# A change to a kernel

A Trainium2 kernel in raw Bass. Each change is traced through the code before it is run; then its result is given, and at the end why.

## The inputs

From the reference program:

~~~python
D_MODEL = 1024
BATCH = 1
SEQ = 512
DEPTH = 2
DEC_BATCH = 8
DEC_SEQ = 16
PAST_LEN = 256
CHUNK = 64
N_EVEN = (DEPTH + 1) // 2
N_ODD = DEPTH // 2
POOL_WINDOWS = (2, 4, 8, 16)
N_POOL_GROUPS = len(POOL_WINDOWS)
D_POOL = D_MODEL // 2
POOL_GROUP = D_POOL // N_POOL_GROUPS
POOL_HIST = max(POOL_WINDOWS) - 1
SG_CHUNK = 128
D_SG = D_MODEL // 2
SG_HEADS = 4
SG_HEAD = D_SG // SG_HEADS
D_IN_EVEN = D_POOL + 2 * D_SG
GLA_HEADS = 4
GLA_DK = D_MODEL // 2 // GLA_HEADS
GLA_DV = D_MODEL // GLA_HEADS
GLA_GATE_RANK = 16
GLA_TAU = 16.0
D_QK = GLA_HEADS * GLA_DK
D_V = GLA_HEADS * GLA_DV
D_IN_ODD = 2 * D_QK + 2 * D_V + GLA_GATE_RANK
D_FF = -(-8 * D_MODEL // (3 * 256)) * 256
EPS = 1e-6
kernel_name = "streaming_pool_sgmlp_gla_hybrid_step"
_drawn_inputs = setup_inputs
def setup_inputs(seed: int = 0) -> dict:
    key = jax.random.key(seed)
    ks = jax.random.split(key, 32)
    nrm = lambda k, shape, s: jax.random.normal(k, shape, jnp.float32) * s
    gain = lambda k, shape: 1.0 + 0.05 * jax.random.normal(k, shape, jnp.float32)
    return {
        'x_prompt': nrm(ks[0], (BATCH, SEQ, D_MODEL), 1.0),
        'x_sample': nrm(ks[1], (DEC_BATCH, DEC_SEQ, D_MODEL), 1.0),
        'state_pool': nrm(ks[2], (N_EVEN, DEC_BATCH, POOL_HIST, D_POOL), 1.0),
        'state_gla': nrm(ks[3], (N_ODD, DEC_BATCH, GLA_HEADS, GLA_DK, GLA_DV), 1.0),
        'pre_mix_g': gain(ks[4], (DEPTH, D_MODEL)),
        'post_mix_g': gain(ks[5], (DEPTH, D_MODEL)),
        'pre_ffn_g': gain(ks[6], (DEPTH, D_MODEL)),
        'post_ffn_g': gain(ks[7], (DEPTH, D_MODEL)),
        'w_in_even': nrm(ks[8], (N_EVEN, D_MODEL, D_IN_EVEN), D_MODEL ** -0.5),
        'w_pool': nrm(ks[9], (N_EVEN, N_POOL_GROUPS, POOL_GROUP, POOL_GROUP), POOL_GROUP ** -0.5),
        'pool_scale': 1.0 + 0.1 * jax.random.normal(ks[10], (N_EVEN, D_POOL), jnp.float32),
        'ln_v_g': gain(ks[11], (N_EVEN, D_SG)),
        'ln_v_b': nrm(ks[12], (N_EVEN, D_SG), 0.02),
        'w_s': nrm(ks[13], (N_EVEN, SG_HEADS, SG_CHUNK, SG_CHUNK), SG_CHUNK ** -0.5),
        'b_s': 1.0 + 0.1 * jax.random.normal(ks[14], (N_EVEN, SG_HEADS, SG_CHUNK), jnp.float32),
        'w_out_even': nrm(ks[15], (N_EVEN, D_POOL + D_SG, D_MODEL), (D_POOL + D_SG) ** -0.5),
        'w_in_odd': nrm(ks[16], (N_ODD, D_MODEL, D_IN_ODD), D_MODEL ** -0.5),
        'w_gate2': nrm(ks[17], (N_ODD, GLA_GATE_RANK, D_QK), GLA_GATE_RANK ** -0.5),
        'b_gate': 1.0 + 0.1 * jax.random.normal(ks[18], (N_ODD, D_QK), jnp.float32),
        'g_onorm': gain(ks[19], (N_ODD, D_V)),
        'w_out_odd': nrm(ks[20], (N_ODD, D_V, D_MODEL), D_V ** -0.5),
        'w_ffn_gate': nrm(ks[21], (DEPTH, D_MODEL, D_FF), D_MODEL ** -0.5),
        'w_ffn_up': nrm(ks[22], (DEPTH, D_MODEL, D_FF), D_MODEL ** -0.5),
        'w_ffn_down': nrm(ks[23], (DEPTH, D_FF, D_MODEL), D_FF ** -0.5),
    }
def setup_inputs(seed=0):
    import zlib
    import numpy as np
    out = dict(_drawn_inputs(seed))
    spreads = {}
    factors = {'ln_v_b': 2.879}
    for name, (base, spread) in spreads.items():
        noise = np.random.default_rng([zlib.crc32(name.encode()), seed]).standard_normal(out[name].shape)
        drawn = base * np.exp(spread * noise) if base else spread * noise
        out[name] = __import__('jax').numpy.asarray(drawn.astype(out[name].dtype))
    for name, factor in factors.items():
        out[name] = (out[name] * factor).astype(out[name].dtype)
    return out
~~~

## The kernel

This version passes the check below. Parts that the changes do not touch are left out, as marked.

~~~python
from contextlib import ExitStack
import concourse.bass as bass
import numpy as np
from concourse import mybir
F32 = mybir.dt.float32
F32R = mybir.dt.float32r
U32 = mybir.dt.uint32
ACT = mybir.ActivationFunctionType
ALU = mybir.AluOpType
P = 128
D = 1024
KB = D // P
PROMPT, STREAMS, STEP = 512, 8, 16
T = PROMPT + STREAMS * STEP
TT = T // P
HALF = T // 2
# ... lines 17 to 19 left out
SG = 512
HEADS, DK, DV = 4, 128, 256
TAU = 16.0
CHUNK = 64
D_FF = 2816
UW = 2 * P
PAIRS = D_FF // UW
# ... lines 27 to 33 stand in the diff
for _pairs, _part in zip(BEFORE, PARTS):
    for _p in _pairs:
        FF_UNIT[_p] = 2 * len(FF_UNIT) + sum(n for _, n in FF_DOWN)
    FF_DOWN.append((2 * len(FF_UNIT) + sum(n for _, n in FF_DOWN), len(_part)))
# ... lines 38 to 47 left out
for _n, (_u, _units) in enumerate(FF_DOWN):
# ... lines 49 to 60 left out
    before = sum(p > pairs[-1] for pairs in BEFORE) * 4 if layer == 0 else 0
# ... lines 62 to 78 left out
SO_NORMED = [_NORMS.index(("kv", h)) + 1 for h in range(HEADS)]
O_NORMED = [_NORMS.index(("norm", t)) + 1 for t in range(PROMPT // P)]
TURNS = [tuple(n) for what, *n in CORE if what == "turn"]
def before(step, kind):
    return sum(what == kind for what, *_ in CORE[:CORE.index(step)])
def encoder(nc, a):
    with ExitStack() as ctx:
        base, end = nc.sbuf_base, nc.sbuf_usable_end
        base = (base + 63) // 64 * 64
        def at(name, offset, shape, dt=F32, parts=P):
            size = 4 * int(np.prod(shape))
            assert base + offset + size <= end, (name, base + offset + size, end)
            return nc.alloc_sbuf_tensor_at(name, [parts, *shape], dt, offset=base + offset)
        K20, K10, K5 = 20480, 10240, 5120
        o_x, o_xh, o_xl, o_y, o_hh, o_hl = (i * K20 for i in range(6))
# ... lines 94 to 99 left out
        o_gate = o_diag + 2560
        o_up = o_gate + K5
        o_late = o_up + K5
        o_const = o_late + K10
        x = at("x", o_x, [KB, T])
        xh = at("xh", o_xh, [KB, T], F32R)
        xl = at("xl", o_xl, [KB, T], F32R)
        y = at("y", o_y, [KB, T])
        hh = at("hh", o_hh, [4, T], F32R)
        hl = at("hl", o_hh + K10, [4, T], F32R)
# ... lines 110 to 112 left out
        rs = at("rs", o_rs, [T])
        sq = at("sq", o_sq, [2, T])
        acc = at("acc", o_acc, [2, T])
        gate = at("gate", o_gate, [2, T])
        up = at("up", o_up, [2, T])
# ... lines 118 to 122 left out
        xq = at("xq", o_x, [KB, T], F32R)
# ... lines 124 to 126 left out
        B11 = frames_block(4, o_late)
# ... lines 128 to 134 left out
        tri = cst[:, P:4 * P].rearrange("p (m t) -> p m t", m=3)
# ... lines 136 to 138 left out
        gains = at("gains", o_const + 2880, [ROWS])
        small = at("small", o_const + 3200, [130])
        elast = at("elast", o_const + 3744, [HEADS, 2 * STREAMS])
# ... lines 142 to 145 left out
        bend = small[:, 110:126]
        uT = at("uT", o_y, [4, T])
        v = at("v", o_y + K10, [TT, SG])
        xin = at("xin", o_y, [TT, D])
        junk = at("junk", o_hl + 6016, [D])
        xg = at("xg", o_hl + 6016 + 4 * D, [4, 4, P])
        AW = 16 + PROMPT + STREAMS * 32
# ... lines 153 to 157 left out
        wsT = at("wsT", o_late, [2, 4, P])
        wpool = at("wpool", o_late + 4096, [4, P])
        lng = at("lng", o_late + 6144, [SG])
        lnb = at("lnb", o_late + 8192, [SG])
        gv = at("gv", o_y, [TT, SG])
        zb = at("zb", o_y + K10, [2, T])
        bs = at("bs", o_gate + 4096, [2, 4 * P])
        hist = at("hist", o_sq, [SG])
        a_last = at("a_last", o_sq + 2048, [4, P])
        wsn = at("wsn", o_acc, [2, 4, P])
        a_out = at("a_out", o_acc, [2, SG])
# ... lines 169 to 185 stand in the diff
        att = at("att", o_sq, [3, 4 * P])
        qm = at("qm", o_sq + 6144, [HEADS, 2, P])
        S = [at("S0", o_gate, [HEADS, DV]), at("S1", o_gate + 4096, [HEADS, DV]), at("S2", o_x + 16384, [HEADS, DV])]
        km = (kend[:, 4], at("km_odd", o_diag, [SG])[:])
        yF = at("yF", o_y, [TT, D])
        xF = at("xF", o_xh, [TT, D])
        gF = at("gF", o_late, [D])
        yg = at("yg", o_xl, [TT, D])
        ps = ctx.enter_context(nc.psum_tensor("ps", [P, 8, 512], F32))
        flat = ps[:].rearrange("p b n -> p (b n)")
        def sem(name):
            return ctx.enter_context(nc.semaphore(name))
        w_loaded = [sem("w_loaded0"), sem("w_loaded1")]
        w_hi, w_lo, w_used = sem("w_hi"), sem("w_lo"), sem("w_used")
        acc_empty = sem("acc_empty")
# ... lines 201 to 223 left out
        silu_done, hid_done, hid_hi, hid_lo = sem("silu_done"), sem("hid_done"), sem("hid_hi"), sem("hid_lo")
        x_spilled, x_back, xn_done = sem("x_spilled"), sem("x_back"), sem("xn_done")
        t_sums, b_hi, b_ready = sem("t_sums"), sem("b_hi"), sem("b_ready")
        s_sums, raw_hi = sem("s_sums"), sem("raw_hi")
# ... lines 228 to 237 stand in the diff
        att_full, att_done, kv_full, s_done = sem("att_full"), sem("att_done"), sem("kv_full"), sem("s_done")
        o_full, skv_full, ss_done = sem("o_full"), sem("skv_full"), sem("ss_done")
        so_full, o_squared, o_ms, o_rstd, o_normed = (sem(n) for n in ("so_full", "o_squared", "o_ms", "o_rstd", "o_normed"))
        r_full_piece, r_scaled, r_silu, gated = (sem(n) for n in ("r_full_piece", "r_scaled", "r_silu", "gated"))
# ... lines 242 to 245 left out
        right_full, left_full = sem("right_full"), sem("left_full")
        y_gained, tile_ms, tile_rstd = sem("y_gained"), sem("tile_ms"), sem("tile_rstd")
        first_scaled, first_ready = sem("first_scaled"), sem("first_ready")
        out_ready, stores = sem("out_ready"), sem("stores")
# ... lines 250 to 256 stand in the diff
        SCORES_BANK, TURN_BANK, O_BANK, KV_BANK = 2, 3, 4, 6
        PRE0 = 0
        X0 = [(i, t) for i in range(2) for t in range(TT)]
# ... lines 260 to 269 left out
        def mixed_k(mv_, k):
            return mv_[0][:, k, 0:T] if k < 4 else mv_[1][:, k, :]
# ... lines 272 to 276 left out
        BOUNDS = (
            dict(n=0, gp=POST_MIX, gq=PRE_FFN, g=G_FF0, x=X_FF0, u=U_FF0),
            dict(n=1, gp=POST_FFN, gq=PRE_MIX + 8, g=G_QK, x=X_IN1, u=U_QK),
            dict(n=2, gp=POST_MIX + 8, gq=PRE_FFN + 8, g=G_FF1, x=X_FF1, u=U_FF1),
# ... lines 281 to 297 left out
        def span(b, n=T):
            return flat[:, 512 * b:512 * b + n]
        def halved(t):
            return t.rearrange("p (h n) -> p h n", h=2)
        def two(t, k):
            return t[:, bass.ds(k, 2), :].rearrange("p m (h n) -> p m h n", h=2)
        def rs_twice():
            return halved(rs[:]).unsqueeze(1).broadcast_to([P, 2, 2, HALF])
        def tile(t):
            return slice(t * P, (t + 1) * P)
# ... lines 308 to 357 left out
        def gain(row):
            return gains[:, row:row + 1]
# ... lines 360 to 373 left out
        def _(sp):
# ... lines 375 to 381 left out
            def load_ffn(layer):
                for n, part in enumerate(PARTS):
# ... lines 384 to 395 left out
            sp.dma_start(rows[0:ROWS, :], a["rows"]).then_inc(rows_loads, 16)
# ... lines 397 to 405 left out
            load(U_V + 1, a["w_in_even"][0, SG:, 4 * UW:], wait=False)
# ... lines 407 to 423 left out
            for sem_ in states_out:
                sp.wait_ge(sem_, 16 * HEADS // 2)
# ... lines 426 to 429 left out
            for t in range(TT):
                dst = a["y_prompt"][0, tile(t), :] if t < 4 else a["y_sample"].rearrange("b s d -> (b s) d")
                if t == TT - 1:
                    sp.wait_ge(out_ready, t + 1)
                    sp.dma_start(dst[:, 0:SG], yF[:, t, 0:SG]).then_inc(stores, 16)
# ... lines 435 to 440 left out
            for sem_ in states_out:
                sp.wait_ge(sem_, 16 * HEADS // 2)
            sp.wait_ge(prompt_out, 16)
        @block.tensor
        def _(pe):
# ... lines 446 to 739 left out
            pe.transpose(ps[:, 0, 0:ROWS], rows[0:ROWS, :], ident[0:ROWS, 0:ROWS]).then_inc(rows_full, 1)
# ... lines 741 to 749 left out
            vh, vl = views(U_V, 4, SG, 0, SG)
# ... lines 751 to 798 left out
            def pooled_products(i):
                gr, b = YA[i]
                pe.wait_ge(pooled_done, 2 * i + 2)
                pe.matmul(span(b)[:, 0:PROMPT], wpool[:, gr, :], winB[:, gr, 16:16 + PROMPT], start=True, stop=True)
                pe.matmul(span(b)[:, PROMPT:T], wpool[:, gr, :],
                          winB[:, gr, 16 + PROMPT:].rearrange("p (b s) -> p b s", s=32)[:, :, 16:], start=True, stop=True).then_inc(ya_full, 1)
            def gate_products(i):
                for h in range(2):
                    for t in range(TT):
                        last = pe.matmul(span(0, 2 * T)[:, T * h:T * (h + 1)][:, tile(t)], v[:, t, tile(2 * i + h)], wsT[:, int(t == 4), 2 * i + h, :], start=True, stop=True)
# ... lines 809 to 834 left out
            for gr in range(4):
                pe.transpose(ps[0:HIST, 4, tile(gr)], winA[:, gr, 1 + PROMPT:16 + PROMPT], ident)
# ... lines 837 to 871 left out
            pe.wait_ge(acc_empty, G_QKS[1] - 1)
            for m in range(2):
                if m == 1:
                    spread(pre_norm(1), norm_banks(G_QK)[2])
                for h in range(2):
                    last = part(views(U_QKS[1]), banks4(G_QKS[1]), xh, xl, m, h, range(KB), KB)
# ... lines 878 to 899 stand in the diff
                b = KT_BANK[h]
                if h < 3:
                    pe.wait_ge(vv_done, (5, 8, 10)[h])
# ... lines 903 to 906 left out
                for t in range(TT):
                    last = pe.transpose(span(b)[:, tile(t)], cum[:, h, tile(t)], ident)
                last.then_inc(kt_full, 1)
            def scores(t):
                if t == 4:
                    pe.wait_ge(kt_done, HEADS)
                    pe.wait_ge(km_done, HEADS)
                else:
                    pe.wait_ge(att_done, t + 1)
                for h in range(HEADS):
                    last = pe.matmul(ps[:, SCORES_BANK, tile(h)], qk[:, 4 + h, tile(t)], qk[:, h, tile(t)], start=True, stop=True)
                last.then_inc(att_full, 1)
            def kv_free(step):
                if before(step, "kv"):
                    pe.wait_ge(ss_done, 4 * before(step, "kv"))
                if before(step, "kvp"):
                    pe.wait_ge(s_done, before(step, "kvp"))
# ... lines 924 to 950 left out
            def keys_values(t, p):
# ... lines 952 to 954 left out
                for h in (2 * p, 2 * p + 1):
                    for odd in range(2):
                        rows_ = slice(CHUNK * odd, CHUNK * odd + CHUNK)
# ... lines 958 to 960 left out
            def frames_out(t):
                pe.wait_ge(att_done, t + 2)
                pe.wait_ge(o_normed, O_NORMED[t] - 1)
                for h in range(HEADS):
                    pe.matmul(span(O_BANK, D)[:, h * DV:(h + 1) * DV], att[:, t % 2, tile(h)], vv[:, t, h * DV:(h + 1) * DV],
                              start=(h % 2 == 0), stop=False, skip_group_check=True)
                pe.wait_ge(s_mid, 2 * t + 2)
                for h in range(HEADS):
                    for odd in range(2):
                        c = 2 * t + odd
                        out = span(O_BANK, D)[CHUNK * odd:CHUNK * odd + CHUNK, h * DV:(h + 1) * DV]
                        last = pe.matmul(out, qk[:, h, c * CHUNK:(c + 1) * CHUNK], state(c)[:, h, :], start=False, stop=True, skip_group_check=True)
                last.then_inc(o_full, 1)
            def r_piece(n):
                u, (m, h) = U_R + n // 4, divmod(n % 4, 2)
                if n < 2:
                    pe.wait_ge(vv_done, TT + n + 1)
# ... lines 978 to 981 left out
                for k in range(KB):
                    for i, (w, mv_) in enumerate(((vh, xh), (vh, xl), (vl, xh))):
# ... lines 984 to 1014 left out
            pe.wait_ge(o_normed, HEADS + 4)
# ... lines 1016 to 1026 left out
        def _(dve):
            steps = [0]
            def step(ins, n=1):
                steps[0] += n
                ins.then_inc(dve_step, 1)
                dve.wait_ge(dve_step, steps[0])
# ... lines 1033 to 1049 left out
            def norm_diag(n, r, eyes, out):
                dve.wait_ge(rstd_done, n + 1)
                shape = list(out.shape)
                dve.tensor_tensor(out, eyes.unsqueeze(1).broadcast_to(shape), r.unsqueeze(2).broadcast_to(shape), ALU.mult).then_inc(diag_done, 1)
# ... lines 1054 to 1061 left out
            def x_lo(B, i):
                dve.wait_ge(xh_done, B["x"] + i + 1)
                dve.scalar_tensor_tensor(half(xl, i), half(x, i), gain(B["gq"] + i % KB), f32(half(xh, i)), ALU.mult, ALU.subtract).then_inc(xl_done, 1)
# ... lines 1065 to 1289 left out
            def y_tile(t, cols, add, bank):
                dst = yF[:, t, cols]
                src = ps[:, bank, 0:cols.stop - cols.start]
                ins = dve.tensor_tensor(dst, dst, src, ALU.add) if add else dve.tensor_copy(dst, src)
# ... lines 1294 to 1371 left out
            dve.tensor_copy(gains[:], ps[:, 0, 0:ROWS]).then_inc(rows_done, 1)
# ... lines 1373 to 1376 left out
            def x0_gained(j):
# ... lines 1378 to 1381 left out
                dve.tensor_tensor(xg[:, j % 4], x0_half(j), gains[:, k:k + 4].unsqueeze(2).broadcast_to([P, 4, P]), ALU.mult).then_inc(xg_done, 1)
            def v0_low(n, wait, done):
                dve.wait_ge(wait, 1)
                cols = slice(2 * SG * n, 2 * SG * (n + 1))
# ... lines 1386 to 1405 left out
            def v_stats(t):
                m = mv[:, 2 * (t % 2):2 * (t % 2) + 2]
                dve.wait_ge(v_gelu, t + 1)
                step(dve.bn_stats(bn6, gv[:, t, :]))
                step(dve.bn_aggr(m, bn6))
                dve.tensor_scalar(vms[:, t % 2:t % 2 + 1], m[:, 1:2], EPS, None, ALU.add).then_inc(vms_done, 1)
            dve.wait_ge(small_loads, 16 * SMALL_LOADS)
            dve.tensor_copy(bs[:, 1, :].rearrange("p (h b s) -> p h b s", h=4, s=STEP),
                            bs[:, 0, :].rearrange("p (h t) -> p h t", h=4)[:, :, 0:STEP].unsqueeze(2).broadcast_to([P, 4, STREAMS, STEP]))
# ... lines 1415 to 1426 left out
            dve.tensor_copy(winA[:, :, 16 + PROMPT:].rearrange("p g (b s) -> p g b s", s=32)[:, :, :, 1:16],
                            ps[:, 5, :].rearrange("p (g n) -> p g n", g=4)[:, :, 0:STREAMS * HIST].rearrange("p g (b s) -> p g b s", s=HIST)).then_inc(hist_done, 1)
            for n in range(2):
                dve.wait_ge(ws_full, n + 1)
                dve.tensor_tensor(wsT[:, n], ps[:, 6 + n, :].rearrange("p (h t) -> p h t", h=4),
                                  tri[:, 2 * n:2 * n + 1, :].broadcast_to([P, 4, P]), ALU.mult).then_inc(ws_done, 1)
            dve.wait_ge(rs_done, 1)
            stream_r = rs[:, PROMPT:].rearrange("p (b s) -> p b s", s=STEP)
            def a_frames(i):
                dve.wait_ge(w_used, used(U_AU + i))
                src, g0, n = banks4(i), 2 - 2 * i, PROMPT - HALF
                out = winA[:, g0:g0 + 2, :]
                dve.tensor_tensor(out[:, :, 16:16 + HALF], src[:, :, 0, :], rs[:, 0:HALF].unsqueeze(1).broadcast_to([P, 2, HALF]), ALU.mult)
                dve.tensor_tensor(out[:, :, 16 + HALF:16 + PROMPT], src[:, :, 1, 0:n],
                                  rs[:, HALF:PROMPT].unsqueeze(1).broadcast_to([P, 2, n]), ALU.mult)
                for m in range(2):
                    last = dve.tensor_tensor(out[:, m, 16 + PROMPT:].rearrange("p (b s) -> p b s", s=32)[:, :, 16:],
                                             src[:, m, 1, n:].rearrange("p (b s) -> p b s", s=STEP), stream_r, ALU.mult)
                last.then_inc(acc_empty, 1)
            def pooled(gr):
                s, out, own, r = (winB, winC)[gr % 2][:, gr, :], winB[:, gr, :], winA[:, gr, :], 1.0 / WINDOWS[gr]
                dve.scalar_tensor_tensor(out[:, 16:16 + PROMPT], s[:, 16:16 + PROMPT], r, own[:, 16:16 + PROMPT], ALU.mult, ALU.subtract).then_inc(pooled_done, 1)
                s, out, own = (t_[:, 16 + PROMPT:].rearrange("p (b s) -> p b s", s=32)[:, :, 16:] for t_ in (s, out, own))
                dve.scalar_tensor_tensor(out, s, r, own, ALU.mult, ALU.subtract).then_inc(pooled_done, 1)
            def ya_low(i):
                gr, b = YA[i]
                dve.wait_ge(xh_done, X_OUT0 + i + 1)
                dve.scalar_tensor_tensor(yal[:, gr, 0:T], span(b), gain(POOL_SCALE + gr), f32(yah[:, gr, 0:T]), ALU.mult, ALU.subtract).then_inc(xl_done, 1)
            def biased(i, out):
                n = P * TT
                src = span(0, 2 * T).rearrange("p (h t n) -> p h t n", h=2, n=P)
# ... lines 1458 to 1460 left out
                dve.tensor_tensor(out[:, :, 0:4, :], src[:, :, 0:4, :], each.unsqueeze(2).broadcast_to([P, 2, 4, P]), ALU.add)
# ... lines 1462 to 1482 left out
            yb_sums = span(0, 2 * T).rearrange("p (h n) -> p h n", h=2)
            step(biased(0, yb_sums))
# ... lines 1485 to 1499 left out
            for j, u in enumerate(U_QKS):
                if j:
                    scaled(two(qk, 2 * j), u, G_QKS[j])
                    if j != 1:
                        lo(u + 2)
                else:
                    dve.wait_ge(acc_empty, G_QK + 1)
                    dve.tensor_tensor(two(qk, 0), two(qk, 0), rs_twice(), ALU.mult)
                    dve.wait_ge(w_used, used(U_G))
# ... lines 1509 to 1525 stand in the diff
                prompt = c[:, 0:PROMPT].rearrange("p (c s) -> p c s", s=CHUNK)
                each = c[:, PROMPT:].rearrange("p (b s) -> p b s", s=STEP)
                dve.tensor_copy(ends[:, 0, :].unsqueeze(2), prompt[:, :, CHUNK - 1:])
                dve.tensor_copy(ends[:, 1, :].unsqueeze(2), each[:, :, STEP - 1:]).then_inc(bend_done, 1)
                dve.wait_ge(bend_done, h + 1)
                dve.wait_ge(exps_done, h + 1)
                dve.tensor_tensor(prompt, ends[:, 0, :].unsqueeze(2).broadcast_to([P, 8, CHUNK]), prompt, ALU.subtract)
                dve.tensor_tensor(each, ends[:, 1, :].unsqueeze(2).broadcast_to([P, 8, STEP]), each, ALU.subtract).then_inc(dist_done, 1)
                dve.scalar_tensor_tensor(qk[:, h, :], qk[:, h, :], DK ** -0.5, eq[:], ALU.mult, ALU.mult)
                dve.wait_ge(dist_exp, h + 1)
                dve.tensor_tensor(c, c, qk[:, 4 + h, :], ALU.mult)
                dve.tensor_tensor(qk[:, 4 + h, :], qk[:, 4 + h, :], ek[:], ALU.mult).then_inc(head_done, 1)
# ... lines 1538 to 1540 left out
            def masked(n, slot, mask):
                dve.wait_ge(att_full, n + 1)
                dve.copy_predicated(att[:, slot, :].rearrange("p (h t) -> p h t", h=HEADS),
                                    tri[:, mask:mask + 1, :].bitcast(U32).broadcast_to([P, HEADS, P]),
                                    ps[:, SCORES_BANK, :].rearrange("p (h t) -> p h t", h=HEADS)).then_inc(att_done, 1)
            def normed(t, heads):
# ... lines 1547 to 1553 left out
                for h in heads:
                    src = span(O_BANK, D)[:, h * DV:(h + 1) * DV] if len(heads) > 1 else ps[:, SO_BANK[h % 2], 0:DV]
# ... lines 1556 to 1561 left out
            for what, *n in CORE:
                if what == "ends":
                    h, = n
                    dve.wait_ge(kt_full, h + 1)
                    for i in range(2):
                        last = dve.tensor_scalar(km[i][:, tile(h)], span(KT_BANK[h])[:, tile(4)], par[:, i:i + 1], None, ALU.mult)
# ... lines 1568 to 1578 left out
                elif what == "kv":
# ... lines 1580 to 1582 left out
                    for q in (2 * i, 2 * i + 1):
                        dve.wait_ge(skv_full, 4 * h + q + 1)
                        for odd in range(2):
                            b = 2 * q + odd
                            dve.scalar_tensor_tensor(Ss[:, h % 2, b, :], Ss[:, h % 2, b, :], elast[:, h, STREAMS + b:STREAMS + b + 1],
# ... lines 1588 to 1590 left out
                elif what == "kvp":
# ... lines 1592 to 1598 left out
                    for odd in range(2):
# ... lines 1600 to 1602 left out
                        for h in (2 * p, 2 * p + 1):
                            last = dve.scalar_tensor_tensor(state(c + 1)[:, h, :], state(c)[:, h, :], elast[:, h, c:c + 1],
# ... lines 1605 to 1608 left out
                elif what == "norm":
                    normed(n[0], list(range(HEADS)))
# ... lines 1611 to 1621 left out
                elif what == "gate":
# ... lines 1623 to 1625 left out
                    dve.scalar_tensor_tensor(rg[:, k, :], qk[:, k, :], gain(O_NORM + k), rg[:, k, :], ALU.mult, ALU.mult).then_inc(gated, 1)
# ... lines 1627 to 1635 left out
        def _(act):
# ... lines 1637 to 1640 left out
            def hi(u):
                hi_wait(u)
                act.activation(wsh[:, u % 2, :], flat_stage(u), ACT.Copy).then_inc(w_hi, 1)
            def hi_first(u):
                hi_wait(u)
                act.activation(wsh[:, u % 2, 0:2 * SG], flat_stage(u)[:, 0:2 * SG], ACT.Copy)
            def hi_second(u):
                act.activation(wsh[:, u % 2, 2 * SG:], flat_stage(u)[:, 2 * SG:], ACT.Copy).then_inc(w_hi, 1)
            def raw_first(u):
                hi_wait(u)
                act.activation(wbh[u % 2][:, 0:2, :].rearrange("p b (k c) -> p (b k) c", c=P),
                               flat_stage(u).rearrange("p (k c) -> p k c", c=UW)[:, :, 0:P], ACT.Copy)
            def raw_second(u):
                act.activation(of_four(wbh[u % 2][:, 2, :]), blocks(u)[3], ACT.Copy).then_inc(raw_hi, 1)
# ... lines 1655 to 1657 left out
            def sums_second(u, n):
                act.wait_ge(s_sums, 4 * n + 4)
                act.activation(wsh[:, u % 2, 2 * SG:], wsum[:, 2:4, :].rearrange("p i c -> p (i c)"), ACT.Copy).then_inc(w_hi, 1)
# ... lines 1661 to 1678 left out
            def hi_ahead(B):
# ... lines 1680 to 1682 left out
                act.activation(dst, src, ACT.Copy).then_inc(w_hi if B["n"] == 1 else ahead_hi, 1)
            def rs_copy(n, b):
                act.wait_ge(r_full, n + 1)
                act.activation(halved(rs[:]), ps[:, b:b + 2, 0:HALF], ACT.Copy).then_inc(rs_done, 1)
            def boundary(B, u):
                n, squared = B["n"], 0
                for i in range(PIECES):
                    wait_x_added(act, n, i)
                    act.activation(half(xh, i), half(x, i), ACT.Copy, scale=gain(B["gq"] + i % KB)).then_inc(xh_done, 1)
# ... lines 1692 to 1706 left out
                if n == 1:
                    act.wait_ge(w_used, used(u))
                    act.activation(two(qk, 0), banks4(G_QK), ACT.Copy).then_inc(acc_empty, 1)
                    hi(u + 2)
                else:
                    act.activation(wh[:, (u + 1) % 2, :, P:], blocks_of(u + 1, 1), ACT.Copy).then_inc(w_hi, 1)
# ... lines 1713 to 1715 left out
                    act.activation(two(gate, 0), banks4(B["g"]), ACT.Copy).then_inc(acc_empty, 1)
                    hi(u + 2)
                rs_copy(pre_norm(n), norm_banks(B["g"])[2] if n == 1 else first_banks(B))
            def product_out(dst, g, i, n, full):
                act.wait_ge(prod_full, 6 * n + full)
                act.activation(dst, acc_bank(g, i), ACT.Copy).then_inc(prod_out, 1)
# ... lines 1722 to 1737 left out
            def hid_high(layer, p):
                i = SLOT[p]
                act.activation(hh[:, 2 * i:2 * i + 2, :], up[:], ACT.Copy).then_inc(hid_hi, 1)
            def frames_hi(b, src):
                act.activation(b[0], src, ACT.Copy).then_inc(b_hi, 1)
# ... lines 1743 to 1808 left out
            def first_columns(t):
                act.wait_ge(tile_rstd, t + 1)
                act.wait_ge(y_gained, t + 1)
                act.activation(yF[:, t, 0:UW], yg[:, t, 0:UW], ACT.Copy, scale=rstd[:, t:t + 1]).then_inc(first_scaled, 1)
            def last_ffn():
# ... lines 1814 to 1822 left out
                def x_copy(t):
                    act.wait_ge(xF_full, t + 1)
                    act.activation(xF[:, t, :], span(tile_bank(1, 0), D), ACT.Copy).then_inc(xF_done, 1)
# ... lines 1826 to 1845 left out
                act.dma_start(a["y_sample"].rearrange("b s d -> (b s) d")[:, SG:], yF[:, 4, SG:]).then_inc(stores, 16)
            for t in range(2):
                act.dma_start(xin[:, t, 0:SG], a["x_prompt"][0, tile(t), 0:SG]).then_inc(x_load[t], 16)
            act.wait_ge(x_load[0], 16)
            act.dma_start(stage[:, 0, 2 * SG:].rearrange("p (k c) -> p k c", c=SG),
                          a["w_in_even"][0, 2 * P:4 * P, 4 * UW:].rearrange("(k p) c -> p k c", p=P)).then_inc(v1_load, 16)
            def x0_high(j):
                act.wait_ge(xg_done, j + 1)
                act.activation(x0_frames(xh, j), xg[:, j % 4], ACT.Copy).then_inc(x0_hi, 1)
            def x0_copy(j):
                act.wait_ge(x0_full, j + 1)
                act.activation(x0_frames(x, j), x0_half(j), ACT.Copy).then_inc(x0_done, 1)
            def v0_high(n, wait, done):
                act.wait_ge(wait, 16)
                cols = slice(2 * SG * n, 2 * SG * (n + 1))
                act.activation(wsh[:, 0, cols], stage[:, 0, cols], ACT.Copy).then_inc(done, 1)
# ... lines 1862 to 1882 left out
            for t in range(TT):
# ... lines 1884 to 1887 left out
                act.activation(gv[:, t, :], ps[:, t, :], ACT.Gelu_apprx_tanh, scale=rpre[:, t:t + 1]).then_inc(v_gelu, 1)
                if t == 3:
                    rs_copy(PRE0, 6)
            def ya_high(i):
                gr, b = YA[i]
                act.wait_ge(ya_full, i + 1)
                act.activation(yah[:, gr, 0:T], span(b), ACT.Copy, scale=gain(POOL_SCALE + gr)).then_inc(xh_done, 1)
# ... lines 1895 to 1897 left out
            def yb_high(i):
                act.wait_ge(yb_done, i + 1)
                act.activation(xh[:, 4 + 2 * i:6 + 2 * i, :], uT[:, 2 * i:2 * i + 2, :], ACT.Copy).then_inc(yb_hi, 1)
# ... lines 1901 to 1907 left out
            act.activation(a_last[:].rearrange("p g (b s) -> p g b s", s=STEP),
                           winA[:, :, 16 + PROMPT:].rearrange("p g (b s) -> p g b s", s=32)[:, :, :, 16:], ACT.Copy).then_inc(a_last_done, 1)
            act.wait_ge(last_a_full, 1)
            act.activation(a_out[0:HIST, 0, :], ps[0:HIST, 4, :], ACT.Copy).then_inc(last_a_done, 1)
            act.activation(a_out[:, 1, :], ps[:, 5, :], ACT.Copy).then_inc(last_a_done, 1)
# ... lines 1913 to 1916 left out
            for b in range(STREAMS):
                act.dma_start(a["pool_sample"][0, b], a_out[b * STEP + 1:(b + 1) * STEP, 1, :]).then_inc(mixer_stores, 16)
# ... lines 1919 to 1927 left out
            act.wait_ge(mixer_stores, 16 * MIXER_STORES)
            y_units(BOUNDS[0], [U_OUT0 + m + 2 for m in range(3)])
            boundary(BOUNDS[0], U_FF0)
# ... lines 1931 to 1956 stand in the diff
                        act.wait_ge(vv_full, 4 * p + t + 1)
                    else:
                        act.wait_ge(w_used, used(U_VV + 2 * p + 1))
                    act.activation(vv[:, t, p * 512:(p + 1) * 512], ps[:, b, :], ACT.Copy, scale=rpre[:, t:t + 1]).then_inc(vv_done, 1)
# ... lines 1961 to 1970 left out
            for what, *n in CORE:
                if what == "ends":
                    h, = n
                    act.wait_ge(kt_full, h + 1)
                    act.activation(kend[:, 0:4, tile(h)], span(KT_BANK[h])[:, 0:PROMPT].rearrange("p (t n) -> p t n", n=P), ACT.Copy).then_inc(kt_done, 1)
# ... lines 1976 to 1987 left out
                elif what == "turn":
                    t, i = n
                    act.wait_ge(o_turned, TURNS.index((t, i)) + 1)
                    act.activation(qk[:, 4 * i:4 * i + 4, tile(t)], ps[:, turn_bank(t, i), :].rearrange("p (k n) -> p k n", n=P), ACT.Copy).then_inc(o_back, 1)
                elif what == "gate":
                    k, = n
                    act.wait_ge(gated, k + 1)
                    act.activation(oh[:, k, :], rg[:, k, :], ACT.Copy).then_inc(xh_done, 1)
                elif what in ("out", "o"):
# ... lines 1997 to 1999 left out
                    else:
                        heads, t = range(HEADS), n[0]
                        act.wait_ge(o_full, n[0] + 1)
                    for h in heads:
                        src = ps[:, SO_BANK[h % 2], 0:DV] if what == "out" else span(O_BANK, D)[:, h * DV:(h + 1) * DV]
# ... lines 2005 to 2013 left out
        def _(pool):
            steps = [0]
            def step(ins):
                steps[0] += 1
                ins.then_inc(pool_step, 1)
                pool.wait_ge(pool_step, steps[0])
# ... lines 2020 to 2041 left out
            pool.memset(winA[:, :, 16 + PROMPT:].rearrange("p g (b s) -> p g b s", s=32)[:, :, :, 0:1], 0.0).then_inc(zeroed, 1)
# ... lines 2043 to 2048 left out
            for b in range(STREAMS):
                pool.dma_start(wsn[b * STEP:(b + 1) * STEP, 1, :, b * STEP:(b + 1) * STEP], w_s[0:STEP, :, 0:STEP]).then_inc(small_loads, 16)
            pool.dma_start(bs[:, 0, :], a["b_s"][0].rearrange("h t -> (h t)").partition_broadcast(P)).then_inc(small_loads, 16)
            pool.dma_start(wpool[:], a["w_pool"][0].rearrange("g c d -> c g d")).then_inc(small_loads, 16)
            pool.dma_start(lng[:], a["ln_v_g"][0].partition_broadcast(P)).then_inc(small_loads, 16)
            pool.dma_start(lnb[:], a["ln_v_b"][0].partition_broadcast(P)).then_inc(small_loads, 16)
# ... lines 2055 to 2065 left out
            for i in range(2):
                g0 = 2 - 2 * i
                pool.wait_ge(acc_empty, i + 1)
                for n, (src, dst) in enumerate(((winA, winB), (winB, winC), (winC, winB), (winB, winC))[0:g0 + 2]):
                    w, s0, first = 1 << n, (2 << n) - 1, max(n, g0)
                    step(pool.tensor_tensor(dst[:, first:g0 + 2, s0:], src[:, first:g0 + 2, s0:], src[:, first:g0 + 2, s0 - w:AW - w], ALU.add))
# ... lines 2072 to 2100 left out
                    for j in range(int(p == PLAIN), 2):
                        weight_sums(layer, p, j)
                pool.wait_ge(w_used, used(last_gate_up(layer)))
            ffn(BOUNDS[0], 0)
# ... lines 2105 to 2116 stand in the diff
            pool.wait_ge(head_done, HEADS)
            pool.memset(att[:], 0.0).then_inc(cleared, 1)
            step(pool.memset(qm[:], 0.0))
            q4 = qk[:, 0:HEADS, tile(4)].rearrange("p h (q two s) -> p h q two s", two=2, s=STEP)
            m4 = qm[:].rearrange("p h o (q two s) -> p h o q two s", two=2, s=STEP)
            for n in range(2):
                for h in range(HEADS):
                    last = pool.tensor_copy(m4[:, h, n, :, n, :], q4[:, h, :, n, :])
            last.then_inc(cleared, 1)
            pool.wait_ge(kt_full, HEADS)
            pool.memset(state(0)[:], 0.0).then_inc(cleared, 1)
            norms = 0
            for what, *n in CORE:
# ... lines 2130 to 2132 left out
                c0, heads = (16 + n[0], 1) if what == "kv" else (4 * n[0], HEADS)
# ... lines 2134 to 2146 left out
            pool.dma_start(gF[:], a["post_ffn_g"][1].partition_broadcast(P)).then_inc(gain_load, 16)
# ... lines 2148 to 2162 left out
def constants():
    s, t = np.indices((P, P))
    masks = [(s <= t) & (s // n == t // n) for n in (P, CHUNK, STEP)]
    frames = np.arange(16)
    fix = [w / np.minimum(w, frames + 1) for w in WINDOWS]
# ... lines 2168 to 2173 stand in the diff
    "sg_v_sample": (1, STREAMS, STEP, SG),
    "gla_prompt": (1, 1, HEADS, DK, DV), "gla_sample": (1, STREAMS, HEADS, DK, DV),
}
def kernel(**inputs):
    import concourse.bacc as bacc
    from concourse.bass_utils import run_bass_kernel_spmd
# ... lines 2180 to 2186 stand in the diff
    aps["x_spill"] = nc.dram_tensor("x_spill", (P, KB * T), F32, kind="Internal").ap()
    encoder(nc, aps)
    r = run_bass_kernel_spmd(nc, [arrays], core_ids=[0])
    return tuple(r.results[0][name] for name in _OUTS)
~~~

## The check

Each version is built for the chip and then run in the instruction-level simulator with its race detector on. The run must end, and the outputs must be finite and agree with the reference within bounds. A version can fail by a data race, a semaphore race, a deadlock, NaN or inf, wrong values, a read of memory that it has not written, or a refusal by the build. The simulator fills memory that was never written with NaN and refuses most reads of bytes that still belong to an earlier tile.

## Change 1, to the kernel above

~~~diff
--- before.py
+++ after.py
@@ -27,7 +27,7 @@
 PLAIN = 2
 PARTS = ((0, 1), (2, 3), (4, 5), (6, 7), (8,), (9, 10))
 CONSTS = 4 * P + 66
-PRE_MIX, POST_MIX, PRE_FFN, POST_FFN, POOL_SCALE, O_NORM, ROWS = 0, 16, 32, 48, 64, 68, 76
+PRE_MIX, POST_MIX, PRE_FFN, POST_FFN, POOL_SCALE, O_NORM, B_GATE, ROWS = 0, 16, 32, 48, 64, 68, 76, 80
 BEFORE = ((0, 1), (2, 3), (4, 5), (6, 7), (8, 9), (10,))
 SLOT = (0, 1, 0, 1, 0, 1, 0, 1, 0, 1, 0)
 FF_UNIT, FF_DOWN = {}, []
@@ -169,17 +169,17 @@
         rows = at("rows", o_diag, [P])
         qk = at("qk", o_hh, [8, T])
         vv = at("vv", o_hl, [TT, D])
-        la = at("la", o_y, [TT, SG])
+        la = at("la", o_y, [HEADS, T])
         Ss = at("Ss", o_x, [2, STREAMS, DV])
         rg = at("rg", o_y, [KB, T])
         oh = at("oh", o_hh, [KB, T], F32R)
         ol = at("ol", o_hl, [KB, T], F32R)
         o_sq_junk = at("o_sq_junk", o_gate + 8192, [DV])
-        lmin = at("lmin", o_gate, [TT, SG])
+        lmin = at("lmin", o_gate, [HEADS, T])
         cum = at("cum", o_gate, [HEADS, T])
         zf = at("zf", o_diag, [T])
         w2 = at("w2", o_late, [SG])
-        bg = at("bg", o_late + 2048, [SG])
+        going = at("going", o_late + 2048, [T])
         kend = at("kend", o_late, [TT, SG])
         eq = at("eq", o_sq, [T])
         ek = at("ek", o_sq + 2560, [T])
@@ -228,10 +228,10 @@
         prod_full, prod_out, c_done = sem("prod_full"), sem("prod_out"), sem("c_done")
         w2_zeroed, gate_loads = sem("w2_zeroed"), sem("gate_loads")
         vv_full, vv_done = sem("vv_full"), sem("vv_done")
-        gate_full, gx_done, gabs_done, gln_done, la_done = (sem(n) for n in ("gate_full", "gx_done", "gabs_done", "gln_done", "la_done"))
+        gate_full, gmin_done, gabs_done, gln_done, la_done = (sem(n) for n in ("gate_full", "gmin_done", "gabs_done", "gln_done", "la_done"))
         states_in = [sem("states_in0"), sem("states_in1")]
         states_out = [sem("states_out0"), sem("states_out1")]
-        cum_full, cum_done, bend_done, exps_done = sem("cum_full"), sem("cum_done"), sem("bend_done"), sem("exps_done")
+        cum_done, bend_done, exps_done = sem("cum_done"), sem("bend_done"), sem("exps_done")
         dist_done, dist_exp, head_done = sem("dist_done"), sem("dist_exp"), sem("head_done")
         s_mid = sem("s_mid")
         kt_full, kt_done, km_done, cleared = (sem(n) for n in ("kt_full", "kt_done", "km_done", "cleared"))
@@ -250,7 +250,7 @@
         SMALL_LOADS = 1 + 2 + STREAMS + 4
         MIXER_STORES = 1 + STREAMS + 1
         U_QKS = (U_QK, U_QK + 2, U_QK + 3, U_QK + 4)
-        GATE_BANKS = (6, 7, 4, 5, 0)
+        GATE_BANKS = (4, 6, 0, 2)
         G_QKS = (G_QK, G_QK + 2, G_QK + 3, G_QK + 4)
         KT_BANK = (4, 2, 6, 4)
         SO_BANK = (3, 4)
@@ -878,22 +878,21 @@
             last.then_inc(w_used, 1)
             pe.wait_ge(acc_empty, G_G + 1)
             pe.wait_ge(gate_loads, 32)
-            for t, b in enumerate(GATE_BANKS):
-                if t == 4:
+            for h, b in enumerate(GATE_BANKS):
+                if h == 2:
                     pe.wait_ge(acc_empty, G_QKS[1] + 1)
-                pe.matmul(ps[:, b, :], zf[:, tile(t)], w2[:], start=True, stop=True).then_inc(gate_full, 1)
-            pe.wait_ge(gx_done, 4)
+                for i in range(2):
+                    last = pe.matmul(ps[:, b + i, 0:HALF], w2[:, tile(h)], zf[:, i * HALF:(i + 1) * HALF], start=True, stop=True)
+                last.then_inc(gate_full, 1)
+            pe.wait_ge(gmin_done, 2)
+            pe.wait_ge(gabs_done, 2)
             unit(U_QKS[2], G_QKS[2], xh, xl)
-            pe.wait_ge(gx_done, TT)
+            pe.wait_ge(gmin_done, HEADS)
+            pe.wait_ge(gabs_done, HEADS)
             unit(U_QKS[3], G_QKS[3], xh, xl)
-            pe.wait_ge(la_done, 1)
-            for h, b in enumerate((4, 6, 0, 2)):
-                pe.wait_ge(acc_empty, G_QKS[2 if h < 2 else 3] + 1)
-                for t in range(TT):
-                    last = pe.matmul(span(b)[:, tile(t)], la[:, t, tile(h)], tri[:, 1 if t < 4 else 2, :], start=True, stop=True)
-                last.then_inc(cum_full, 1)
-            for p, (banks, waits) in enumerate((((4, 5, 6, 7, 2), [(cum_done, 1), (cum_done, 1), (cum_done, 2), (cum_done, 2), (cum_done, 4)]),
-                                                ((0, 1, 3, 6, 7), [(cum_done, 3), (cum_done, 3), (cum_done, 4), (vv_done, 3), (vv_done, 4)]))):
+            qk_out = [(acc_empty, G_QKS[2] + 1), (acc_empty, G_QKS[3] + 1)]
+            for p, (banks, waits) in enumerate((((4, 5, 6, 7, 2), [qk_out[0]] * 4 + [qk_out[1]]),
+                                                ((0, 1, 3, 6, 7), [qk_out[1]] * 3 + [(vv_done, 3), (vv_done, 4)]))):
                 frames_unit(U_VV + 2 * p, banks, 0, wait=lambda t: pe.wait_ge(*waits[t]))
                 frames_unit(U_VV + 2 * p + 1, banks, 1, event=vv_full)
             def ends(h):
@@ -1509,17 +1508,17 @@
                     dve.tensor_tensor(halved(zf[:]), banks4(G_G)[:, 0], halved(rs[:]), ALU.mult).then_inc(acc_empty, 1)
                     lo(U_G + 2)
                 if j == 1:
-                    for t, b in enumerate(GATE_BANKS):
-                        dve.wait_ge(gate_full, t + 1)
-                        dve.tensor_tensor(la[:, t, :], ps[:, b, :], bg[:], ALU.add).then_inc(gx_done, 1)
-                    dve.wait_ge(gx_done, TT)
-                    step(dve.tensor_scalar(lmin[:], la[:], 0.0, None, ALU.min))
-                    dve.scalar_tensor_tensor(la[:], lmin[:], -2.0, la[:], ALU.mult, ALU.add).then_inc(gabs_done, 1)
+                    for h, b in enumerate(GATE_BANKS):
+                        dve.wait_ge(gate_full, h + 1)
+                        dve.tensor_scalar(halved(lmin[:, h, :]), ps[:, b:b + 2, 0:HALF], gain(B_GATE + h), 0.0, ALU.add, ALU.min).then_inc(gmin_done, 1)
                     lo(u + 2)
                 if j == 2:
                     dve.wait_ge(gln_done, 1)
                     dve.tensor_tensor(la[:], lmin[:], la[:], ALU.subtract).then_inc(la_done, 1)
+            dve.wait_ge(gate_loads, 32)
             for h in range(HEADS):
+                dve.wait_ge(la_done, 1)
+                dve.tensor_tensor_scan(cum[:, h, :], going[:], la[:, h, :], 0.0, ALU.mult, ALU.add).then_inc(cum_done, 1)
                 dve.wait_ge(cum_done, h + 1)
                 ends = bend.rearrange("p (n c) -> p n c", n=2)
                 c = cum[:, h, :]
@@ -1931,26 +1930,26 @@
             ffn(BOUNDS[1])
             boundary(BOUNDS[1], U_QK)
             hi(U_QK + 3)
+            for h, b in enumerate(GATE_BANKS):
+                act.wait_ge(gate_full, h + 1)
+                act.activation(halved(la[:, h, :]), ps[:, b:b + 2, 0:HALF], ACT.Abs, bias=gain(B_GATE + h)).then_inc(gabs_done, 1)
             hi(U_QK + 4)
-            act.wait_ge(gabs_done, 1)
+            act.wait_ge(gabs_done, HEADS)
             act.activation(la[:], la[:], ACT.Exp, scale=-1.0).then_inc(act_step, 1)
             act.wait_ge(act_step, 1)
             act.activation(la[:], la[:], ACT.Ln, bias=1.0).then_inc(gln_done, 1)
             hi(U_QK + 5)
             hi(U_QK + 6)
-            for h, b in enumerate((4, 6, 0, 2)):
-                act.wait_ge(cum_full, h + 1)
-                act.activation(cum[:, h, :], span(b), ACT.Copy, scale=1.0 / TAU).then_inc(cum_done, 1)
             def exps(h):
                 act.wait_ge(cum_done, h + 1)
                 if h:
                     act.wait_ge(head_done, h)
-                act.activation(eq[:], cum[:, h, :], ACT.Exp)
-                act.activation(ek[:], cum[:, h, :], ACT.Exp, scale=-1.0)
+                act.activation(eq[:], cum[:, h, :], ACT.Exp, scale=1.0 / TAU)
+                act.activation(ek[:], cum[:, h, :], ACT.Exp, scale=-1.0 / TAU)
                 act.wait_ge(bend_done, h + 1)
-                act.activation(elast[:, h, :], bend, ACT.Exp).then_inc(exps_done, 1)
+                act.activation(elast[:, h, :], bend, ACT.Exp, scale=1.0 / TAU).then_inc(exps_done, 1)
                 act.wait_ge(dist_done, h + 1)
-                act.activation(cum[:, h, :], cum[:, h, :], ACT.Exp).then_inc(dist_exp, 1)
+                act.activation(cum[:, h, :], cum[:, h, :], ACT.Exp, scale=1.0 / TAU).then_inc(dist_exp, 1)
             def v_copy(p, banks):
                 for t, b in enumerate(banks):
                     if t < 4:
@@ -2105,12 +2104,12 @@
             pool.memset(w2[:], 0.0).then_inc(w2_zeroed, 1)
             pool.wait_ge(w2_zeroed, 1)
             pool.dma_start(w2[P - 16:P, :], a["w_gate2"][0]).then_inc(gate_loads, 16)
-            pool.dma_start(bg[:], a["b_gate"][0].partition_broadcast(P)).then_inc(gate_loads, 16)
+            pool.dma_start(going[:], a["going"]).then_inc(gate_loads, 16)
             boundary(BOUNDS[1])
             spill(BOUNDS[1])
             def states_load(h):
                 pool.dma_start(Ss[:, h % 2], a["state_gla"][0, :, h].rearrange("b k v -> k b v")).then_inc(states_in[h % 2], 16)
-            pool.wait_ge(cum_full, HEADS)
+            pool.wait_ge(la_done, 1)
             pool.wait_ge(x_spilled, 16 * 2)
             states_load(0)
             states_load(1)
@@ -2168,6 +2167,10 @@
     odd = (np.arange(P) // STEP) % 2
     parts = [np.eye(P), *masks, np.broadcast_to(np.concatenate(fix), (P, 64)), np.stack([1 - odd, odd], 1)]
     return np.concatenate([np.asarray(x, np.float32) for x in parts], 1)
+def going():
+    t = np.arange(T)
+    starts = np.where(t < PROMPT, t % CHUNK, (t - PROMPT) % STEP) == 0
+    return np.ascontiguousarray(np.broadcast_to(np.where(starts, 0, 1).astype(np.float32), (P, T)))
 _OUTS = {
     "y_prompt": (1, PROMPT, D), "y_sample": (STREAMS, STEP, D),
     "pool_prompt": (1, 1, HIST, SG), "pool_sample": (1, STREAMS, HIST, SG),
@@ -2180,7 +2183,9 @@
     nc = bacc.Bacc("TRN2", target_bir_lowering=False, num_devices=1)
     arrays = {name: np.ascontiguousarray(x) for name, x in inputs.items()}
     arrays["consts"] = constants()
-    arrays["rows"] = np.concatenate([arrays[name].reshape(-1, P) for name in ("pre_mix_g", "post_mix_g", "pre_ffn_g", "post_ffn_g", "pool_scale", "g_onorm")])
+    arrays["rows"] = np.concatenate([arrays[name].reshape(-1, P) for name in ("pre_mix_g", "post_mix_g", "pre_ffn_g", "post_ffn_g", "pool_scale", "g_onorm", "b_gate")])
+    del arrays["b_gate"]
+    arrays["going"] = going()
     aps = {name: nc.dram_tensor(name, x.shape, mybir.dt.from_np(x.dtype), kind="ExternalInput").ap() for name, x in arrays.items()}
     for name, shape in _OUTS.items():
         aps[name] = nc.dram_tensor(name, shape, F32, kind="ExternalOutput").ap()
~~~

### Trace

1. Hunks in order.
- `ROWS` goes 76 to 80, with `B_GATE` = 76.
- `la` and `lmin` become [HEADS, T]; `bg` becomes `going` [T] at o_late+2048.
- `gx_done` becomes `gmin_done`; `cum_full` is removed.
- `GATE_BANKS` becomes (4, 6, 0, 2), two banks per head.
- PE: transposed gate product, new waits before two units, cumulative matmuls removed, new waits for vv banks.
- DVE: fused bias and min from PSUM, then a scan per head.
- ACT: Abs with bias from PSUM; 1/TAU moves into `exps`.
- Pool: loads `going`; `states_load` waits on `la_done`.
- Host: `going()`, `rows` gains b_gate, `b_gate` leaves the arrays.

2. Does the larger gains tile overrun? `gains` starts at o_const+2880; 80·4 = 320 bytes ends at 3200, exactly where `small` starts. Row order: 16+16+16+16+4+8 = 76, then b_gate's 512/128 = 4 rows, 76 to 79. `gain(B_GATE + h)` is channel h·128+p, matching the new layout. The load, transpose and copy all use `ROWS`. Fits.

3. Sizes and aliases. `la` is 4·640·4 = 10240 bytes, equal to 5·512·4 before; `lmin` likewise. `cum` and `lmin` share o_gate. The scan writes `cum[:, h, :]` only after `dve.wait_ge(la_done, 1)`, and la_done comes from the instruction that reads all of `lmin`. That overwrite is ordered.

4. `going` covers o_late+2048 to 4608, and `kend[:, 1]` and `kend[:, 2]` lie over it. Can ACT write kend while a later head's scan reads going? ACT writes kend in the CORE loop under `kt_full`. The calls of `exps` are in unprinted lines before that loop, and exps(3) waits `cum_done` 4, meaning the last scan is finished. With those calls there, ACT's strict FIFO orders it; the call lines are left out. The load is waited for by `dve.wait_ge(gate_loads, 32)`, the full count of two DMAs.

5. Gate product by hand. For h=0, `w2[:, tile(0)]` is [128,128] stationary and `zf[:, 0:320]` moving, so ps[:,4,0:320] is channel by token; i=1 goes to bank 5. h=1 takes banks 6 and 7. h=2 waits acc_empty G_QKS[1]+1, then takes 0,1; h=3 takes 2,3. Each matmul stays within one bank with start=True. Rows of w2 outside the last 16 are zeroed. Shapes agree: `halved(lmin[:, h, :])` is [P,2,320], as is `ps[:, b:b + 2, 0:HALF]`.

6. Reuse of banks: G_QKS[2] has G_G's parity, banks 4 to 7, and waits gmin_done 2 and gabs_done 2. G_QKS[3] takes 0 to 3 and waits for 4 of each. Both readers are covered. For vv, the first pass waits qk_out[0] for 4 to 7 and qk_out[1] for 2; the second waits qk_out[1] for 0,1,3 and vv_done 3,4 for 6,7. Those waits name the drains of these banks.

7. Deadlock? ACT now blocks on gate_full 1 to 4 before `hi(U_QK + 4)`. Gate matmuls need units up to U_QK+2, whose highs precede, and acc_empty G_QKS[1]+1 from DVE's j=1 `scaled`, which precedes DVE's gate loop. DVE's `lo(u + 2)` for U_QK+4 follows; ACT reaches that high after Abs. In the head loop scan h supplies cum_done h+1, then bend_done h+1, and exps(h) returns exps_done. No cycle appears in the printed lines.

8. Values. x = gate+b; min(x,0) − ln(1+exp(−|x|)) is the log-sigmoid. The scan forms going·state+la, with going 0 at every 64th prompt token and every 16th sample token, as masks 1 and 2 did. All four Exp uses (eq, ek, elast, distance) carry 1/TAU. Same arithmetic.

9. Who orders ACT and DVE on the gate banks? DVE: `dve.wait_ge(gate_full, h + 1)` then reads `ps[:, b:b + 2, 0:HALF]`. ACT: `act.wait_ge(gate_full, h + 1)` then reads the same slice. For h=0 both are released by gate_full 1 and read banks 4 and 5 on all partitions. Neither waits on the other's gmin_done or gabs_done; PE waits for both, too late to separate them. The Trainium skill's page "PSUM — Partial Sum Buffer" says that ScalarE and VectorE reading one bank and quadrant together raise a collision, reads against reads included, and return wrong data. DVE may arrive late because of `scaled` at j=1, but for h=2 and 3 nothing forces a gap. In contrast, the `ends` readers, both released by kt_full, take columns 0:512 and `tile(4)`, which are different banks. This one stays open.

10. Is `lmin` ordered before its read? DVE writes it with `.then_inc(gmin_done, 1)` per head. DVE later reads it in `dve.tensor_tensor(la[:], lmin[:], la[:], ALU.subtract)` after `dve.wait_ge(gln_done, 1)`. The removed code held `step(...)` on the lmin write. gln_done follows Exp, which waits `gabs_done` HEADS, which follows gate_full; none depends on gmin_done. Through PE, unit U_QKS[2] waits gmin_done 2, and j=2's `scaled` takes that unit's output, so heads 0 and 1 are covered. gmin_done 4 is waited for only before unit U_QKS[3], which DVE's j=2 step does not need. Heads 2 and 3 therefore have no semaphore path to the read. The skill's VectorE page states that the drain does not make a same-engine read after write safe, though one intervening DVE op removed the stale reads it measured; `lo` and `scaled` intervene here. A detector that follows semaphores can still report it. The bodies of `lo` and `scaled` are left out, so a covering wait there cannot be excluded.

11. Remaining places. `scan` then `bend` copies: `dve.wait_ge(cum_done, h + 1)` closes. ACT Abs to Exp: own gabs_done wait. `states_load` on o_x still waits x_spilled 32. ACT's Abs write into o_y follows gate_full, as DVE's old write did. `b_gate` has no printed user left.

12. Weighing: arithmetic, space and progress close. Two orders do not: the unordered ACT and DVE reads of each gate bank pair, met first, and the lmin read for heads 2 and 3. Both are kinds of data race. Doubt remains whether the detector counts two reads of one bank, and whether it accepts DVE's own order. The expectation leans to a race report.

Verdict before the run: it fails with a data race (chance of passing: 42 in 100).

### Result

The version failed with a data race.

~~~text
PsumBankConflict: PSUM bank conflict (core 0): Activation READ(ps) and the earlier DVE READ(ps) both use PSUM bank 4, partitions 0-31, and nothing orders them: the earlier instruction is DVE instruction #434 and engine Activation is only synchronized with DVE instructions through #431.
Prior Instruction I-10328 : DVE TensorScalarPtr wait:S[gate_full]>=1 out=[dt.float32@lmin_115_set:[[2560, 128], [1, 640]]] in=[dt.float32@ps_set+2048:[[4096, 128], [512, 2], [1, 320]], dt.float32@gains_82_set+76:[[80, 128], [1, 1]], 0] op0=AluOpType.add reverse0=False op1=AluOpType.min reverse1=False apply_transpose=False is_tensor_scalar_addr=False is_scalar_tensor_tensor=False is_tensor_tensor_scan=False negate_second_output=False  update:S[gmin_done]++1
Current Instruction I-12055 : ACT Activation wait:S[gate_full]>=1 out=[dt.float32@la_109_set:[[2560, 128], [1, 640]]] in=[dt.float32@ps_set+2048:[[4096, 128], [512, 2], [1, 320]], dt.float32@gains_82_set+76:[[80, 128], [1, 1]], 1, 0] func=ActivationFunctionType.Abs  update:S[gabs_done]++1
~~~

## Trying a fix

Step 9 found this fault. I-10328 is DVE's bias and min, I-12055 is ACT's Abs; both wait only for gate_full 1 and read bank 4. ACT is synchronized with DVE only through #431, short of #434. Each Abs needs its head's gmin_done, which also closes step 10.

~~~diff
--- before.py
+++ after.py
@@ -1932,5 +1932,5 @@
             hi(U_QK + 3)
             for h, b in enumerate(GATE_BANKS):
-                act.wait_ge(gate_full, h + 1)
+                act.wait_ge(gmin_done, h + 1)
                 act.activation(halved(la[:, h, :]), ps[:, b:b + 2, 0:HALF], ACT.Abs, bias=gain(B_GATE + h)).then_inc(gabs_done, 1)
             hi(U_QK + 4)
~~~

gmin_done h+1 follows DVE's read of both banks and, through DVE's own wait, the matmuls of gate_full h+1. The chain gmin_done, gabs_done, gln_done now orders all four lmin writes before their later read. DVE's gate loop waits for nothing from these Abs instructions, so no cycle appears. No space changes. The remaining risk is a second fault hidden so far, such as an alias of la or going in left-out lines; a pass is likelier. Chance of passing: 80 in 100.

The patched version passed the check.

The run confirms that the `gmin_done` wait closes the reported conflict and that no other fault showed; the patched version was not run on a chip. The patch cures the fault. DVE's and ACT's reads of one head's banks can no longer overlap, which the banks forbid anyway; DVE may still go on to the next head. PE's two `gmin_done` waits are now implied by its `gabs_done` waits. The run did not test the `lmin` order separately.

## Why change 1 failed

The deciding rule comes from the PSUM page that step 9 names, and the check enforces it: two engines may not touch one bank and quadrant at once, reads included. Before the change DVE alone read the gate products, so no such order was needed.

A chip would be harmed where the reads overlap: the page measured ScalarE-read against VectorE-read raising `PSUM_COLLISION` on 20 of 20 executes, mostly with wrong data. This kernel on a chip: not run.

The trace in hindsight. The verdict before the run was right, and step 9 decided it. The result settles the doubt in step 12 over two reads of one bank: the detector counts them.

Step 10's doubt, `lmin` of heads 2 and 3, was not reported, so it stays open for the failing version. The patched version lacks it: `gln_done` follows `gabs_done` 4, which now follows `gmin_done` 4. Step 4 rested on left-out calls of `exps`, step 6 on unprinted bank choices, step 10 on the unprinted `lo` and `scaled`.

To carry over. When a change has two of TensorE, ScalarE and VectorE access one PSUM bank and quadrant, reads included, check that semaphores order the two accesses, directly or through another engine. A shared wait on the producer does not order its two readers.
